# Moving the first gate/up weight sums and the fourth token-tile difference of each block pair from the Vector engine to GpSimd

A Trainium2 kernel in raw Bass, reviewed for correctness before it was run.

## The reference

~~~python
import jax, jax.numpy as jnp
from jax import lax
import numpy as np
D_MODEL = 1024
BATCH = 1
SEQ = 2048
DEPTH = 1
ATTN_HEADS = 8
ATTN_KV_HEADS = 2
ATTN_HEAD_DIM = 64
ATTN_GROUP = ATTN_HEADS // ATTN_KV_HEADS
WINDOW = 128
ATTN_BLOCK = 128
ROT_DIM = ATTN_HEAD_DIM // 4
ROPE_THETA = 500000.0
ATTN_Q_WIDTH = ATTN_HEADS * ATTN_HEAD_DIM
ATTN_KV_WIDTH = ATTN_KV_HEADS * ATTN_HEAD_DIM
DN_HEADS = 4
DN_KEY_DIM = 128
DN_VAL_DIM = 128
DN_CONV = 4
DN_CHUNK = 64
DN_K_WIDTH = DN_HEADS * DN_KEY_DIM
DN_V_WIDTH = DN_HEADS * DN_VAL_DIM
DN_CONV_DIM = 2 * DN_K_WIDTH + DN_V_WIDTH
MIX_WIDTH = ATTN_Q_WIDTH + DN_V_WIDTH
FFN_HIDDEN = ((-(-8 * D_MODEL // 3) + 255) // 256) * 256
NORM_EPS = 1e-6
IN_SPLIT_SIZES = (ATTN_Q_WIDTH, ATTN_KV_WIDTH, ATTN_KV_WIDTH, DN_CONV_DIM,
                  DN_HEADS, DN_HEADS, DN_V_WIDTH, D_MODEL, D_MODEL)
IN_WIDTH = sum(IN_SPLIT_SIZES)
kernel_name = "hybrid_swa_sink_gdn_swiglu_adaln"
F32 = jnp.float32
def rms_norm(x, gain):
    xf = x.astype(F32)
    y = xf * lax.rsqrt(jnp.mean(xf * xf, axis=-1, keepdims=True) + NORM_EPS)
    return (y * gain.astype(F32)).astype(x.dtype)
def l2_norm(x):
    return x * lax.rsqrt(jnp.sum(x * x, axis=-1, keepdims=True) + NORM_EPS)
def modulate(h, shift, scale):
    return h * (1 + scale[:, None, :]) + shift[:, None, :]
def partial_rope(x, cos, sin):
    half = ROT_DIM // 2
    x1 = x[..., :half].astype(F32)
    x2 = x[..., half:ROT_DIM].astype(F32)
    rot = jnp.concatenate([x1 * cos - x2 * sin, x2 * cos + x1 * sin], axis=-1)
    return jnp.concatenate([rot.astype(x.dtype), x[..., ROT_DIM:]], axis=-1)
def sliding_window_attention(q, k, v, sinks):
    B, S = q.shape[0], q.shape[1]
    nb = S // ATTN_BLOCK
    qb = q.astype(F32).reshape(B, nb, ATTN_BLOCK, ATTN_KV_HEADS, ATTN_GROUP, ATTN_HEAD_DIM)
    def with_prev(t):
        tb = t.astype(F32).reshape(B, nb, ATTN_BLOCK, ATTN_KV_HEADS, ATTN_HEAD_DIM)
        prev = jnp.pad(tb, ((0, 0), (1, 0), (0, 0), (0, 0), (0, 0)))[:, :-1]
        return jnp.concatenate([prev, tb], axis=2)
    kb = with_prev(k)
    vb = with_prev(v)
    s = jnp.einsum('bnqhgd,bnkhd->bnhgqk', qb, kb) * (ATTN_HEAD_DIM ** -0.5)
    qi = jnp.arange(ATTN_BLOCK)[:, None] + ATTN_BLOCK
    kj = jnp.arange(2 * ATTN_BLOCK)[None, :]
    dist = qi - kj
    band = (dist >= 0) & (dist < WINDOW)
    key_pos = jnp.arange(nb)[:, None] * ATTN_BLOCK + kj - ATTN_BLOCK
    valid = band[None] & (key_pos >= 0)[:, None, :]
    s = jnp.where(valid[None, :, None, None], s, -jnp.inf)
    sink = sinks.astype(F32).reshape(ATTN_KV_HEADS, ATTN_GROUP)[None, None, :, :, None, None]
    m = jnp.maximum(jnp.max(s, axis=-1, keepdims=True), sink)
    p = jnp.exp(s - m)
    probs = p / (jnp.sum(p, axis=-1, keepdims=True) + jnp.exp(sink - m))
    o = jnp.einsum('bnhgqk,bnkhd->bnqhgd', probs, vb)
    return o.reshape(B, S, ATTN_Q_WIDTH)
def causal_short_conv(x, w):
    y = lax.conv_general_dilated(x, w, window_strides=(1,), padding=[(DN_CONV - 1, 0)],
                                 dimension_numbers=('NWC', 'WIO', 'NWC'),
                                 feature_group_count=x.shape[-1])
    return jax.nn.silu(y)
def gated_delta_rule(q, k, v, g, beta):
    B, S, H, dk = q.shape
    dv = v.shape[-1]
    n = S // DN_CHUNK
    C = DN_CHUNK
    def chunk(t):
        return t.reshape(B, n, C, H, -1).transpose(0, 1, 3, 2, 4)
    q = chunk(q) * (dk ** -0.5)
    k = chunk(k)
    v = chunk(v)
    g = g.reshape(B, n, C, H).transpose(0, 1, 3, 2)
    beta = beta.reshape(B, n, C, H).transpose(0, 1, 3, 2)
    gc = jnp.cumsum(g, axis=-1)
    incl = jnp.tril(jnp.ones((C, C), dtype=bool))
    strict = jnp.tril(jnp.ones((C, C), dtype=bool), -1)
    decay = jnp.exp(jnp.where(incl, gc[..., :, None] - gc[..., None, :], -jnp.inf))
    kb = k * beta[..., None]
    L = jnp.where(strict, jnp.einsum('bnhid,bnhjd->bnhij', kb, k) * decay, 0.0)
    eye = jnp.eye(C, dtype=F32)
    T = lax.linalg.triangular_solve(L + eye, jnp.broadcast_to(eye, L.shape), left_side=True,
                                    lower=True, unit_diagonal=True)
    u = jnp.einsum('bnhij,bnhjd->bnhid', T, v * beta[..., None])
    w = jnp.einsum('bnhij,bnhjd->bnhid', T, kb * jnp.exp(gc)[..., None])
    a_intra = jnp.einsum('bnhid,bnhjd->bnhij', q, k) * decay
    q_dec = q * jnp.exp(gc)[..., None]
    g_last = gc[..., -1:]
    k_dec = k * jnp.exp(g_last - gc)[..., None]
    chunk_decay = jnp.exp(g_last[..., 0])
    def step(state, xs):
        u_c, w_c, q_c, k_c, a_c, d_c = xs
        v_new = u_c - jnp.einsum('bhcd,bhde->bhce', w_c, state)
        o_c = (jnp.einsum('bhcd,bhde->bhce', q_c, state)
               + jnp.einsum('bhij,bhje->bhie', a_c, v_new))
        state = state * d_c[..., None, None] + jnp.einsum('bhcd,bhce->bhde', k_c, v_new)
        return state, o_c
    xs = (jnp.moveaxis(u, 1, 0), jnp.moveaxis(w, 1, 0), jnp.moveaxis(q_dec, 1, 0),
          jnp.moveaxis(k_dec, 1, 0), jnp.moveaxis(a_intra, 1, 0), jnp.moveaxis(chunk_decay, 1, 0))
    state0 = jnp.zeros((B, H, dk, dv), dtype=F32)
    _, o = lax.scan(step, state0, xs)
    return o.transpose(1, 0, 3, 2, 4).reshape(B, S, H, dv)
def token_mixers(h, positions, w_in, conv_w, q_norm_g, k_norm_g, sinks, a_log, dt_bias,
                 dn_norm_g, w_branch, w_out):
    B, S, _ = h.shape
    split_idx = np.cumsum(IN_SPLIT_SIZES)[:-1].tolist()
    proj = h @ w_in
    aq, ak, av, dn_qkv, dn_b, dn_a, dn_z, gate_a, gate_d = jnp.split(proj, split_idx, axis=-1)
    aq = rms_norm(aq.reshape(B, S, ATTN_HEADS, ATTN_HEAD_DIM), q_norm_g)
    ak = rms_norm(ak.reshape(B, S, ATTN_KV_HEADS, ATTN_HEAD_DIM), k_norm_g)
    av = av.reshape(B, S, ATTN_KV_HEADS, ATTN_HEAD_DIM)
    inv_freq = ROPE_THETA ** (-jnp.arange(0, ROT_DIM, 2, dtype=F32) / ROT_DIM)
    ang = positions.astype(F32)[..., None] * inv_freq
    cos = jnp.cos(ang)[:, :, None, :]
    sin = jnp.sin(ang)[:, :, None, :]
    aq = partial_rope(aq, cos, sin)
    ak = partial_rope(ak, cos, sin)
    o_attn = sliding_window_attention(aq, ak, av, sinks)
    qkv = causal_short_conv(dn_qkv, conv_w)
    dq, dk_, dv_ = jnp.split(qkv, [DN_K_WIDTH, 2 * DN_K_WIDTH], axis=-1)
    dq = l2_norm(dq.reshape(B, S, DN_HEADS, DN_KEY_DIM).astype(F32))
    dk_ = l2_norm(dk_.reshape(B, S, DN_HEADS, DN_KEY_DIM).astype(F32))
    dv_ = dv_.reshape(B, S, DN_HEADS, DN_VAL_DIM).astype(F32)
    beta = jax.nn.sigmoid(dn_b.astype(F32))
    g = -jnp.exp(a_log.astype(F32)) * jax.nn.softplus(dn_a.astype(F32) + dt_bias.astype(F32))
    o_dn = gated_delta_rule(dq, dk_, dv_, g, beta)
    o_dn = rms_norm(o_dn, dn_norm_g) * jax.nn.silu(
        dn_z.astype(F32).reshape(B, S, DN_HEADS, DN_VAL_DIM))
    o_dn = o_dn.reshape(B, S, DN_V_WIDTH)
    y_attn = o_attn.astype(h.dtype) @ w_branch[:ATTN_Q_WIDTH]
    y_dn = o_dn.astype(h.dtype) @ w_branch[ATTN_Q_WIDTH:]
    merged = jax.nn.sigmoid(gate_a) * y_attn + jax.nn.sigmoid(gate_d) * y_dn
    return merged @ w_out
def swiglu(h, w_gate_up, w_down):
    gate, up = jnp.split(h @ w_gate_up, 2, axis=-1)
    return (jax.nn.silu(gate) * up) @ w_down
def setup_inputs(seed: int = 0) -> dict:
    key = jax.random.key(seed)
    ks = jax.random.split(key, 24)
    D = D_MODEL
    def nrm(k, shape, fan_in):
        return jax.random.normal(k, shape, F32) * (fan_in ** -0.5)
    def gain(k, shape):
        return 1.0 + 0.02 * jax.random.normal(k, shape, F32)
    x = jax.random.normal(ks[0], (BATCH, SEQ, D), F32)
    c = jax.random.normal(ks[1], (BATCH, D), F32)
    offset = jax.random.randint(ks[2], (BATCH, 1), 0, 4096, dtype=jnp.int32)
    positions = offset + jnp.arange(SEQ, dtype=jnp.int32)[None, :]
    dt = jnp.exp(jax.random.uniform(ks[13], (DEPTH, DN_HEADS), F32,
                                    jnp.log(0.001), jnp.log(0.1)))
    return {
        "x": x,
        "c": c,
        "positions": positions,
        "ada_w": nrm(ks[3], (DEPTH, D, 6 * D), D),
        "ada_b": 0.01 * jax.random.normal(ks[4], (DEPTH, 6 * D), F32),
        "norm1_g": gain(ks[5], (DEPTH, D)),
        "w_in": nrm(ks[6], (DEPTH, D, IN_WIDTH), D),
        "conv_w": nrm(ks[7], (DEPTH, DN_CONV, 1, DN_CONV_DIM), DN_CONV),
        "q_norm_g": gain(ks[8], (DEPTH, ATTN_HEAD_DIM)),
        "k_norm_g": gain(ks[9], (DEPTH, ATTN_HEAD_DIM)),
        "sinks": 0.5 * jax.random.normal(ks[10], (DEPTH, ATTN_HEADS), F32),
        "a_log": jnp.log(jax.random.uniform(ks[11], (DEPTH, DN_HEADS), F32, 1.0, 16.0)),
        "dt_bias": dt + jnp.log(-jnp.expm1(-dt)),
        "dn_norm_g": gain(ks[12], (DEPTH, DN_VAL_DIM)),
        "w_branch": nrm(ks[14], (DEPTH, MIX_WIDTH, D), ATTN_Q_WIDTH),
        "w_out": nrm(ks[15], (DEPTH, D, D), D),
        "norm2_g": gain(ks[16], (DEPTH, D)),
        "w_gate_up": nrm(ks[17], (DEPTH, D, 2 * FFN_HIDDEN), D),
        "w_down": nrm(ks[18], (DEPTH, FFN_HIDDEN, D), FFN_HIDDEN),
    }
def reference(x, c, positions, ada_w, ada_b, norm1_g, w_in, conv_w, q_norm_g, k_norm_g,
              sinks, a_log, dt_bias, dn_norm_g, w_branch, w_out, norm2_g, w_gate_up, w_down):
    cond = jax.nn.silu(c)
    for l in range(DEPTH):
        mod = cond @ ada_w[l] + ada_b[l]
        shift1, scale1, gate1, shift2, scale2, gate2 = jnp.split(mod, 6, axis=-1)
        h = modulate(rms_norm(x, norm1_g[l]), shift1, scale1)
        x = x + gate1[:, None, :] * token_mixers(
            h, positions, w_in[l], conv_w[l], q_norm_g[l], k_norm_g[l], sinks[l], a_log[l],
            dt_bias[l], dn_norm_g[l], w_branch[l], w_out[l])
        h = modulate(rms_norm(x, norm2_g[l]), shift2, scale2)
        x = x + gate2[:, None, :] * swiglu(h, w_gate_up[l], w_down[l])
    return x
_drawn_inputs = setup_inputs
def setup_inputs(seed=0):
    import zlib
    import numpy as np
    out = dict(_drawn_inputs(seed))
    spreads = {}
    factors = {'ada_b': 3.852,
     'norm1_g': 6.297,
     'q_norm_g': 36.043,
     'k_norm_g': 33.046,
     'sinks': 200.0,
     'dn_norm_g': 22.564,
     'norm2_g': 15.323}
    for name, (base, spread) in spreads.items():
        noise = np.random.default_rng([zlib.crc32(name.encode()), seed]).standard_normal(out[name].shape)
        drawn = base * np.exp(spread * noise) if base else spread * noise
        out[name] = __import__('jax').numpy.asarray(drawn.astype(out[name].dtype))
    for name, factor in factors.items():
        out[name] = (out[name] * factor).astype(out[name].dtype)
    return out
~~~

## The kernel before

This version passed the check below.

Parts that the change does not touch are left out, as marked.

~~~python
import concourse.bass as bass
from concourse import mybir
import numpy as np
P = 128
D = 1024
SEQ = 2048
HEADS, KV_HEADS, HEAD_DIM = 8, 2, 64
GROUP = HEADS // KV_HEADS
ROT = HEAD_DIM // 4
THETA = 500000.0
DN_HEADS, DN_DIM, TAPS = 4, 128, 4
FFN = 2816
EPS = 1e-6
KD = D // P
BLK = 512
NB = SEQ // BLK
NT = BLK // P
QKW = (HEADS + KV_HEADS) * HEAD_DIM
ATW = QKW + KV_HEADS * HEAD_DIM
DNT = 3 * DN_HEADS
NFT = FFN // P
NPAIR = NFT // 2
HALO = TAPS - 1
PAIRS = tuple(i + GROUP * a for i in range(GROUP) for a in range(KV_HEADS))
BASE = 32
NBASE = P // BASE
NC = NT * DN_HEADS
GROUPS = P // 32
GCK = 32 + NC
C_DN = ATW
C_BA = C_DN + DNT * P
C_Z = C_BA + 2 * DN_HEADS
C_GA = C_Z + DN_HEADS * DN_DIM
C_GD = C_GA + D
U_DN = 0
U_AT = U_DN + DNT
U_Z = U_AT + 2 * (ATW // 256)
U_GATE = U_Z + 4
U_BRANCH = U_GATE + 2 * KD
U_OUT = U_BRANCH + KD
U_PER = U_OUT + 8
RING = 3
assert U_PER % RING == 0
UW = 1024
J_BA = 0
J_DN = J_BA + 2
J_AT = J_DN + DNT
J_Z = J_AT + 2 * 3
J_GATE = J_Z + 4
J_BRANCH = J_GATE + 2 * KD
J_OUT = J_BRANCH + 2 * KD
J_PER = J_OUT + 8
assert J_PER % 4 == 0
LAST = NB - 1
N_OPEN, N_DOWN = 0, 4
N_NEXT = (1, 2, 5, 6)
N_OUT = {1: 3, 3: 7}
NORMS = 8
# ... lines 59 to 64 left out
SQUARE_AT = {2: (0,), 3: (1,), 4: (2,), 5: (3,), 6: (4, 5), 7: (6, 7)}
SCALE_AT = {2: (0,), 3: (1, 2), 4: (3, 4), 5: (5, 6), 6: (7,)}
def j_dn(c):
    return J_DN + c if c >= 2 else c
J_BOTH = J_BA + 2
# ... lines 70 to 81 left out
UNITS, BANKS = sequence()
# ... lines 83 to 94 left out
LAST_USE, HALVES = last_uses()
ADA_FIRST, ADA_TURNS = 4, 12
ADA_PIECE = (2, 0, 3, 1) + tuple(range(4, 12))
ADA_ROWS = (0, 1, 2, 3)
ADA_SUMS = (4, 5, 6, 7, 8, 9, 10, 11)
ADA_BUFFER = (0, 1, 2, 3, 0, 1, 0, 1, 0, 1, 0, 1)
ADA_LANDED = (16, 16, 16, 16, 48, 48, 80, 80, 112, 112, 144, 144)
ADA_BANK = (2, 3, 2, 3, 2, 2, 2, 2, 2, 2, 2, 2)
ADA_ISSUE = {4: (0,), 6: (1,), 18: (2,), 20: (3,)}
# ... lines 104 to 111 left out
GATE_ORDER = gate_order()
GATE_AT = {step: n for n, step in enumerate(GATE_ORDER)}
N_GATE = len(GATE_ORDER)
DOWN_PRODUCTS = (1, 2, 6, 5, 7, 3, 4)
DOWN_ORDER = [(p, kk) for p in DOWN_PRODUCTS for kk in range(NPAIR)]
N_DOWN_STEPS = len(DOWN_ORDER)
N_STEPS = N_GATE + N_DOWN_STEPS
assert N_GATE == 7 * NFT and N_STEPS == 231
SUMMED = [p in (3, 5, 6, 7) for _, p in GATE_ORDER] + [p in (3, 6, 7) for p, _ in DOWN_ORDER]
N_SUMS = sum(SUMMED)
PARTS, W_AHEAD, T_RING = 6, 3, 5
HIDDEN_AT = {1: 0, 2: 1, 3: 2, 5: 3, 6: 4, 7: 5, 4: 6}
FW = 512
# ... lines 125 to 139 left out
ACT_TASKS, SUM_TASKS = act_tasks(), sum_tasks()
# ... lines 141 to 145 left out
def layer_program(nc, x, cond, pos, ada_w, ada_bc, g1, g2, qkg, sinks, a_log, dt_bias, conv_w,
                  dn_g, w_ba_cols, wstream, wgate, wdown, out):
    fp32, fp32r, i8, i32 = mybir.dt.float32, mybir.dt.float32r, mybir.dt.int8, mybir.dt.int32
    ALU, ACT, AX = mybir.AluOpType, mybir.ActivationFunctionType, mybir.AxisListType
# ... lines 150 to 206 left out
    HW = [P, DN_HEADS, P]
# ... lines 208 to 249 left out
    WQ = NPAIR * FW * 4
# ... lines 251 to 272 left out
    fw_hi = [at(f"fw_hi{k}", [P, FW], fp32r, place_hi + 2048 * k)[0] for k in range(PARTS)]
    fw_lo = [at(f"fw_lo{k}", [P, FW], fp32r, place_lo + 2048 * k)[0] for k in range(PARTS)]
    ident = sb("ident", [P, P])
    tri = sb("tri", [P, P])
# ... lines 277 to 311 left out
    TH = [P, NT, DN_HEADS]
# ... lines 313 to 322 left out
    d_bias = sb("d_bias", [P, 4])
    w_sa1 = sb("w_sa1", [P, FW])
    w_sa = (w_sa0, w_sa1)
    NPOS = SEQ // P
    pos_i, o = at("pos_i", [P, NPOS], i32, place_pos)
# ... lines 328 to 331 left out
    park_nt, park_at, park_kd, park_vr, image_t, image_u = [
        nc.dram_tensor(f"scratch_{n}", (P, NC, P), fp32, kind="Internal").ap()
        for n in ("nt", "at", "kd", "vr", "t", "u")]
    park_x = [nc.dram_tensor(f"scratch_x{b}", (P, KD, BLK), fp32, kind="Internal").ap() for b in range(NB)]
    park_t = [nc.dram_tensor(f"scratch_hid{k}", (NPAIR, P, 7, BLK), fp32, kind="Internal").ap() for k in range(NB // 2)]
    gb = nc.alloc_psum_tensor("gb", [P, 4 * 512], fp32)
    mb = nc.alloc_psum_tensor("mb", [P, 4 * 512], fp32)
# ... lines 339 to 366 left out
    def sig(name, per, before=0):
        return Signal(nc.alloc_semaphore(name), per, before)
    w_loaded = [nc.alloc_semaphore(f"w_loaded{s}") for s in range(RING)]
# ... lines 370 to 375 left out
    def root_of(which):
        return mb[:, 0:512] if which in N_OUT.values() else mb[:, 512:1024]
    def gate_raw(b, v):
        return raw_last if v % 4 == 3 else w_raw[(U_PER * (b + 1) + v % 4) % RING]
    def part_slot(b, n):
        r = n + W_AHEAD
        return 2 * ((U_PER * (b + 1) + r // 2 - 1) % RING) + r % 2
    def raw_slot(m):
        return (m + 1) % 6
    def weight_part(b, n):
        if n < N_GATE:
            i, p = GATE_ORDER[n]
            if p in (1, 2):
                return gate_raw(b, 2 * i)[:, (p - 1) * FW:p * FW]
            if p == 4:
                return gate_raw(b, 2 * i + 1)[:, FW:2 * FW]
            return (w_sa if p in (5, 3) else w_sb)[i % 2][:, :]
        p, kk = DOWN_ORDER[n - N_GATE]
        if p in (1, 2, 4):
# ... lines 395 to 404 left out
    a_evac, v_evac = nc.alloc_semaphore("a_evac"), nc.alloc_semaphore("v_evac")
# ... lines 406 to 408 left out
    n_added, n_stat, n_ms, n_pow, n_spread = [
        nc.alloc_semaphore(f"n_{s}") for s in ("added", "stat", "ms", "pow", "spread")]
    x_loaded = nc.alloc_semaphore("x_loaded")
# ... lines 412 to 425 left out
        sig(s, NT) for s in ("tok_turned", "d_sq", "d_ssq", "d_root", "vr_ready", "kd_ready", "masked", "gram", "decays",
                             "f_ready", "q_decayed")]
    parked = [sig(f"parked{k}", 128) for k in range(2)]
    gathered, imaged_t, imaged_u, first_t, first_u = [
        sig(s, 16 * NBASE) for s in ("gathered", "imaged_t", "imaged_u", "first_t", "first_u")]
    begun, inverted, transposed = sig("begun", 1), sig("inverted", 1), sig("transposed", 1)
    summed = sig("summed", 2 * NT)
    tri_loaded = [sig(f"tri_loaded{k}", 96) for k in range(2)]
    vr_loaded, ak_loaded = sig("vr_loaded", 64), sig("ak_loaded", 128)
    x_prod, x_ready, y_prod, t_merged, ks_prod, r_ready, x2_prod, x2_ready, up_prod, u_merged = [
        sig(s, NT) for s in ("x_prod", "x_ready", "y_prod", "t_merged", "ks_prod", "r_ready", "x2_prod", "x2_ready",
                             "up_prod", "u_merged")]
    z_prod, v_ready, kv_prod, s_ready = (sig("z_prod", NT), sig("v_ready", NT), sig("kv_prod", NT), sig("s_ready", NT, 1))
    o_sq, o_ssq, o_rstd, o_ready, o_turned, dn_saved = [
        sig(s, NT) for s in ("o_sq", "o_ssq", "o_rstd", "o_ready", "o_turned", "dn_saved")]
    oT_high, oT_ready = sig("oT_high", 2), sig("oT_ready", 2)
    gate_open, mg_full, mg_high, mg_ready = [sig(s, KD) for s in ("gate_open", "mg_full", "mg_high", "mg_ready")]
    p_sum, p_high, p_ready, p_used = (sig("p_sum", N_SUMS), sig("p_high", N_STEPS), sig("p_ready", N_STEPS),
                                      sig("p_used", N_STEPS))
    gate_acts, gate_sums = sig("gate_acts", len(ACT_TASKS)), sig("gate_sums", len(SUM_TASKS))
    spill_ready = sig("spill_ready", NPAIR)
    tk_raw, tk_high, tk_ready = sig("tk_raw", 12), sig("tk_high", 20), sig("tk_ready", 20)
    raw_in = [nc.alloc_semaphore(f"raw_in{k}") for k in range(6)]
    slots = [sum(raw_slot(step) == k for step in range(N_DOWN_STEPS)) for k in range(6)]
    gate_loads = [16 * (2 * NFT // 4) if k < 4 else 0 for k in range(6)]
    f_loaded = [Signal(raw_in[k], gate_loads[k] + 16 * slots[k]) for k in range(4)]
    t_loaded = [Signal(raw_in[k], gate_loads[k] + 16 * slots[k], gate_loads[k]) for k in range(6)]
    t_high, t_ready = sig("t_high", N_DOWN_STEPS), sig("t_ready", N_DOWN_STEPS)
    d_evac, d_last = sig("d_evac", 28), sig("d_last", 3)
    consts_in, cond_in, pool_set, pos_in, picks_set, picks_summed, w_ba_in = [
        nc.alloc_semaphore(s) for s in ("consts_in", "cond_in", "pool_set", "pos_in", "picks_set", "picks_summed", "w_ba_in")]
    ada_in = [nc.alloc_semaphore(f"ada_in{k}") for k in range(4)]
    c_silu, ada_rows, ada_kept, ada_done, ada_prod, ada_read, ang_done, sin_done, nea_exp = [
        nc.alloc_semaphore(s) for s in ("c_silu", "ada_rows", "ada_kept", "ada_done", "ada_prod", "ada_read", "ang_done",
                                        "sin_done", "nea_exp")]
    zeroed = nc.alloc_semaphore("zeroed")
    ada_half = [nc.alloc_semaphore(f"ada_half{k}") for k in range(4)]
    x_half = nc.alloc_semaphore("x_half")
    alone = nc.alloc_semaphore("alone")
    N_CONSTS, N_COND = 6, 4
    wq_first = [Signal(ada_half[k], 16, 16) for k in range(3)]
    wq_in = {1: Signal(ada_half[3], 48, 16), 2: Signal(x_half, 48, 16), 3: Signal(pos_in, 48, 16)}
    xd_in = [Signal(ada_in[k], 16, (144, 144, 16, 16)[k]) for k in range(4)]
# ... lines 469 to 476 left out
    with nc.Block() as block:
        @block.sync
        def _(sp):
# ... lines 480 to 494 left out
            load_piece(0)
            sp.dma_start(xs[:, first_half, :], x_t[0, :, first_half, :]).then_inc(x_half, 16)
            sp.dma_start(xs[:, last_half, :], x_t[0, :, last_half, :]).then_inc(x_loaded, 16)
            load_piece(1)
            load_unit_at_once(0)
# ... lines 500 to 508 left out
            def load_later(turn):
                former = [t for t in range(turn) if ADA_BUFFER[t] == ADA_BUFFER[turn]]
                if former and former[-1] in ADA_ROWS:
                    sp.wait_ge(ada_rows, ADA_ROWS.index(former[-1]) + 1)
                elif former:
                    sp.wait_ge(ada_done, ADA_SUMS.index(former[-1]) + 1)
                if turn in (8, 9):
# ... lines 516 to 566 left out
            for b in range(NB):
                for u in range(U_PER):
# ... lines 569 to 599 left out
                    if u in (U_BRANCH + 3, U_BRANCH + 4):
# ... lines 601 to 605 left out
                        for k in (0, 2):
                            part = slice(4 * (u - U_BRANCH - 3) + k, 4 * (u - U_BRANCH - 3) + k + 2)
                            sp.dma_start(xs[:, part, :], source[:, part, :]).then_inc(x_loaded, 16)
                    if b == 0 and u == U_DN + 9:
                        clear_images()
# ... lines 611 to 617 left out
                def load_raw(v):
                    sp.dma_start(gate_raw(b, v)[:, :], wgate[v]).then_inc(f_loaded[v % 4].sem, 16)
                for i in range(NFT):
                    for v in (2 * i, 2 * i + 1):
                        if v < 3:
                            sp.wait_ge(w_ready.sem, w_ready.at(b, U_OUT + 6 + v))
                        elif v == 3:
                            sp.wait_ge(dn_saved.sem, dn_saved.at(b, NT))
                        else:
                            sp.wait_ge(p_ready.sem, p_ready.at(be, GATE_AT[i - 2, 4 if v % 2 else 7] + 1))
                        load_raw(v)
                    if i % 2 and i >= 3:
# ... lines 630 to 641 left out
                def load_residual(k):
                    side, first = ((0, 0), (1, 0), (1, 4), (0, 4))[k]
                    part = slice(first, first + 4)
                    sp.dma_start(xd[:, side, part, :], park_x[b - 1 + side][:, part, :]).then_inc(xd_in[k].sem, 16)
                sp.wait_ge(p_used.sem, p_used.at(be, GATE_AT[NFT - 1, 1] + 1))
                load_down(0, 0)
                sp.wait_ge(p_ready.sem, p_ready.at(be, GATE_AT[NFT - 2, 4] + 1))
                for step in range(N_DOWN_STEPS):
                    if step == 0:
                        sp.wait_ge(spilled.sem, spilled.at(be, 16 * (NPAIR - 1)))
                    if step == 2:
                        sp.wait_ge(p_used.sem, p_used.at(be, GATE_AT[NFT - 1, 2] + 1))
                        load_down(0, 1)
                    if step == 3:
                        sp.wait_ge(p_ready.sem, p_ready.at(be, N_GATE))
                    if step == NPAIR - 1:
                        sp.wait_ge(spilled.sem, spilled.at(be, 16 * NPAIR))
# ... lines 659 to 675 left out
                    if step == 61 and b < LAST:
                        sp.wait_ge(p_ready.sem, p_ready.at(be, N_GATE + 55))
                        for k in (0, 2, 4, 6):
                            sp.dma_start(xs_d[:, k:k + 2, :], x_t[b + 1, :, k:k + 2, :]).then_inc(x_loaded, 16)
# ... lines 680 to 683 left out
        def _(pool):
            pool.memset(tri[:, :], 1.0)
            pool.memset(gtm[:, :], 1.0)
            pool.memset(ones[:, :], 1.0)
            pool.memset(ident[:, :], 1.0)
            pool.memset(minus_half[:, :], -0.5)
            pool.memset(plus_half[:, :], 0.5)
            pool.memset(minus_one[:, :], -1.0)
            pool.memset(of_32[:, :], 1.0 / 32)
            pool.memset(neg_first[:, :], -1e30)
            pool.memset(m_prev[:, :], 1)
            pool.memset(halo[:, :, :], 0.0)
            pool.memset(state[:, :, :], 0.0)
            pool.memset(v_prev[:, :], 0.0)
            pool.memset(kT[1][:, :], 0.0)
            pool.drain()
            def keep(ap, pattern, base, mult, op=ALU.is_ge):
                pool.affine_select(out=ap, in_=ap, compare_op=op, fill=0.0, base=base, pattern=pattern,
                                   channel_multiplier=mult)
            keep(ident[:, :], [[-1, P]], 0, 1, ALU.is_equal)
            keep(tri[:, :], [[1, P]], 0, -1)
            keep(gtm[:, :], [[-1, P]], -1, 1)
            keep(m_prev[:, :], [[1, P]], -1, -1)
            pool.drain().then_inc(pool_set, 1)
            def power(dst, src, width, ready, value, done):
                pool.wait_ge(ready.sem, value)
                pool.tensor_tensor(dst, src, minus_half[:, 0:width], ALU.pow).then_inc(done.sem, 1)
            def norm_power(which):
                pool.wait_ge(n_ms, which + 1)
                pool.tensor_tensor(n_rs[:, :], n_ss[:, :], minus_half[:, 0:NT], ALU.pow).then_inc(n_pow, 1)
            norm_power(N_OPEN)
            for b in range(NB):
                def key_root(t):
                    pool.wait_ge(d_ssq.sem, d_ssq.at(b, t + 1))
                    pool.tensor_tensor(d_rt[:, :], d_ss[:, 4:8], plus_half[:, :], ALU.pow).then_inc(d_root.sem, 1)
                def attention_power(t):
                    power(a_rs[:, :], a_ss[:, :], HEADS + KV_HEADS, at_ssq, at_ssq.at(b, t + 1), at_rstd)
                for t in range(NT):
                    key_root(t)
                def invert_sum(t, g):
                    a_sum = a_sm[:, 4 * g:4 * g + 4]
                    pool.wait_ge(exped.sem, exped.at(b, 2 * t + g + 1))
                    pool.tensor_tensor(a_sum, a_sum, minus_one[:, :], ALU.pow).then_inc(summed.sem, 1)
                def out_power(c):
                    power(o_rs[:, :], o_ss[:, :], DN_HEADS, o_ssq, o_ssq.at(b, c + 1), o_rstd)
                attention_power(0)
                for t in range(NT):
                    invert_sum(t, 0)
                    invert_sum(t, 1)
                    if t < 2:
                        attention_power(t + 1)
                    if t == 1:
                        attention_power(3)
                    if t >= 2:
                        out_power(t - 2)
                for c in (2, 3):
                    out_power(c)
                norm_power(N_NEXT[b])
                if b % 2:
                    norm_power(N_OUT[b])
                if b == 1:
                    norm_power(N_DOWN)
        @block.scalar
        def _(act):
            act.wait_ge(cond_in, 16 * N_COND)
            act.activation(cs[:, :], cs[:, :], ACT.Silu).then_inc(c_silu, 1)
            def unit_used(b, u):
                g = b * U_PER + u
                if g >= 0:
                    which, n = LAST_USE[g]
                    signal = full if which == "full" else half_done
                    act.wait_ge(signal.sem, signal.at(0, n))
            def split(b, u):
                s = slot(b, u)
                if b * U_PER + u >= NB * U_PER:
                    return
                act.wait_ge(w_loaded[s], 16 * ((b * U_PER + u) // RING + 1))
                unit_used(b, u - RING)
                if b == 2 and u < RING:
                    act.wait_ge(p_used.sem, p_used.at(0, (229, 231, 227)[u]))
                act.activation(w_hi[s][:, :], w_raw[s][:, :], ACT.Copy).then_inc(w_high.sem, 1)
            def norm_squares(which, k, x_tile):
# ... lines 766 to 772 left out
            def norm_high(which, k):
                mod, source = (1, xs[:, k, :]) if which in (2, 6) else (0, nf[:, k % 2, :])
                act.wait_ge(n_scaled.sem, n_scaled.at(which, k + 1))
                act.activation(h_hi[:, k, :], source, ACT.Identity, bias=mod_b[:, mod, k:k + 1]).then_inc(n_high.sem, 1)
# ... lines 777 to 780 left out
            def high(b, n):
# ... lines 782 to 786 left out
                if n < N_GATE:
                    i, p = GATE_ORDER[n]
                    if p in (1, 4):
                        v = 2 * i + (p == 4)
                        act.wait_ge(f_loaded[v % 4].sem, f_loaded[v % 4].at(be, 16 * (v // 4 + 1)))
                else:
                    p, kk = DOWN_ORDER[n - N_GATE]
                    if p == 1:
                        if kk in (0, 2, 6):
                            act.wait_ge(wq_first[(0, 2, 6).index(kk)].sem, wq_first[(0, 2, 6).index(kk)].at(be, 16))
                    elif kk == 0 and p in (2, 4):
                        act.wait_ge(wq_in[1 if p == 2 else 3].sem, wq_in[1 if p == 2 else 3].at(be, 48))
                if SUMMED[n]:
                    act.wait_ge(p_sum.sem, p_sum.at(be, sums_upto(n)))
                act.activation(fw_hi[part_slot(b, n)][:, :], weight_part(b, n), ACT.Copy).then_inc(p_high.sem, 1)
            def token_high(b, step):
                be, k = b // 2, raw_slot(step)
                act.wait_ge(t_loaded[k].sem, t_loaded[k].at(be, 16 * (step // 6 + 1)))
                if step < T_RING:
                    act.wait_ge(p_used.sem, p_used.at(be, GATE_AT[NFT - 1, 6 if step < 2 else 3] + 1))
                else:
                    act.wait_ge(p_used.sem, p_used.at(be, N_GATE + step - T_RING + 1))
                act.activation(td_hi[step % T_RING][:, :], td_raw[k][:, :], ACT.Copy).then_inc(t_high.sem, 1)
            def keep_product(be, i, p):
                k, kept, taken = {1: (0, "snap1", "c11"), 5: (1, "snap5", "c22"), 6: (2, "snap2", "c12")}[p]
                act.wait_ge(p_used.sem, p_used.at(be, GATE_AT[i, p] + 1))
                if i >= 2:
                    act.wait_ge(gate_sums.sem, gate_sums.at(be, SUM_TASKS[i - 2, taken]))
                act.activation(snap[k][i % 2][:, :], bank_of(i, p), ACT.Copy).then_inc(gate_acts.sem, 1)
            def open_gate(be, i, side):
                act.wait_ge(gate_sums.sem, gate_sums.at(be, SUM_TASKS[i, ("c11", "c12")[side]]))
                act.activation(c_sum[side][i % 2][:, :], c_sum[side][i % 2][:, :], ACT.Silu).then_inc(gate_acts.sem, 1)
            def after_step(b, n):
                i, p = GATE_ORDER[n]
                if p in (1, 5, 6):
                    keep_product(b // 2, i, p)
                if p == 6:
                    open_gate(b // 2, i, 0)
                if p == 7:
                    open_gate(b // 2, i, 1)
            def tile_high(be, which, k):
                raw = {5: k + 1, 6: 5 + k, 2: 8, 3: 8, 4: 9 + k}[which]
                act.wait_ge(tk_raw.sem, tk_raw.at(be, raw))
                if which in (2, 6, 3):
                    hi, source = {2: (b22_hi, x1[:, 4 + k, :]), 6: (t2_hi, xs[:, k, :]), 3: (t3_hi, x1[:, k, :])}[which]
                    bias = d_bias[:, k:k + 1] if which == 3 else mod_b[:, 1, 4 + k:5 + k]
                    act.activation(hi[:, k, :], source, ACT.Identity, bias=bias).then_inc(tk_high.sem, 1)
                else:
                    hi, source = {5: (t1_hi, t_tmp[k % 2][:, :]), 4: (t4_hi, xs[:, 4 + k, :])}[which]
                    act.activation(hi[:, k, :], source, ACT.Copy).then_inc(tk_high.sem, 1)
            def store_quarter(b, k):
                be = b // 2
                side, first, done = ((0, 0, 8), (1, 0, 24), (1, 4, 20), (0, 4, 28))[k]
                for c in range(2):
                    part = slice(first + 2 * c, first + 2 * c + 2)
                    act.wait_ge(d_evac.sem, d_evac.at(be, done - 2 + 2 * c))
                    act.dma_start(out_t[b - 1 + side, :, part, :], xd[:, side, part, :]).then_inc(out_stored[k].sem, 16)
            act.wait_ge(pool_set, 1)
            act.activation(ident_r[:, :], ident[:, :], ACT.Copy)
            act.activation(above[:, :], gtm[:, :], ACT.Copy, scale=-1e30)
            act.wait_ge(picks_summed, 1)
            act.activation(rows_of[:, :, :], of_tile[0:GCK, 0, :].unsqueeze(2).to_broadcast([GCK, NT, P]), ACT.Copy
                           ).then_inc(picks_set, 1)
            def keep_rows(turn):
                act.wait_ge(ada_rows, ADA_ROWS.index(turn) + 1)
# ... lines 852 to 856 left out
            for k in range(KD):
                if k == 4:
                    act.wait_ge(x_loaded, 16)
                norm_squares(N_OPEN, k, xs[:, k, :])
            act.wait_ge(ang_done, 2)
            act.activation(sinb[:, :, :], ang_r[:, :, :], ACT.Sin).then_inc(sin_done, 1)
# ... lines 863 to 1180 left out
        def _(dve):
            TWO_PI = 2 * np.pi
            T1, T2 = 6.25, 17.0 / 512.0
            T3 = TWO_PI - T1 - T2
            HALF = ROT // 2
            freq = (np.float32(THETA) ** (-np.arange(0, ROT, 2, dtype=np.float32) / np.float32(ROT))).astype(np.float32)
            MAGIC = float(1.5 * 2 ** 23)
# ... lines 1188 to 1232 left out
            def norm_low(which, k):
                mod, source = (1, xs[:, k, :]) if which in (2, 6) else (0, nf[:, k % 2, :])
                dve.wait_ge(n_high.sem, n_high.at(rank_of(which), k + 1))
                dve.scalar_tensor_tensor(h_lo[:, k, :], source, mod_b[:, mod, k:k + 1], h_hi[:, k, :].bitcast(fp32),
                                         ALU.add, ALU.subtract).then_inc(n_ready.sem, 1)
            dve.wait_ge(pool_set, 1)
            dve.memset(g_wide[:, :], 0.0)
# ... lines 1240 to 1309 left out
            def low(b, n):
                be, k = b // 2, part_slot(b, n)
                dve.wait_ge(p_high.sem, p_high.at(be, n + 1))
                dve.tensor_tensor(fw_lo[k][:, :], weight_part(b, n), fw_hi[k][:, :].bitcast(fp32), ALU.subtract
                                  ).then_inc(p_ready.sem, 1)
            def weight_sum(b, n):
                be = b // 2
                if not SUMMED[n]:
# ... lines 1318 to 1320 left out
                if n < N_GATE:
                    i, p = GATE_ORDER[n]
                    gate, up = gate_raw(b, 2 * i), gate_raw(b, 2 * i + 1)
                    if p == 5:
                        v = 2 * i + 1
                        dve.wait_ge(f_loaded[v % 4].sem, f_loaded[v % 4].at(be, 16 * (v // 4 + 1)))
                        last = dve.tensor_tensor(out, up[:, 0:FW], up[:, FW:], ALU.add)
                    elif p == 6:
# ... lines 1329 to 1333 left out
                else:
# ... lines 1335 to 1346 left out
                    else:
                        dve.tensor_tensor(out, a12, a11, ALU.add)
                        dve.drain()
                        last = dve.tensor_tensor(out, out, sd[:, kk, :], ALU.subtract)
                last.then_inc(p_sum.sem, 1)
            def token_low(b, step):
                dve.wait_ge(t_high.sem, t_high.at(b // 2, step + 1))
                k = step % T_RING
                dve.tensor_tensor(td_lo[k][:, :], td_raw[raw_slot(step)][:, :], td_hi[k][:, :].bitcast(fp32), ALU.subtract
                                  ).then_inc(t_ready.sem, 1)
            def tile_low(be, which, k):
                place = (5, 6, 2, 3, 4).index(which)
                dve.wait_ge(tk_high.sem, tk_high.at(be, 4 * place + k + 1))
                if which in (2, 6, 3):
                    lo, hi, source = {2: (b22_lo, b22_hi, x1[:, 4 + k, :]), 6: (t2_lo, t2_hi, xs[:, k, :]),
# ... lines 1362 to 1365 left out
                else:
                    lo, hi, source = {5: (t1_lo, t1_hi, t_tmp[k % 2][:, :]), 4: (t4_lo, t4_hi, xs[:, 4 + k, :])}[which]
                    last = dve.tensor_tensor(lo[:, k, :], source, hi[:, k, :].bitcast(fp32), ALU.subtract)
                last.then_inc(tk_ready.sem, 1)
            def hidden_sums(be, q):
                b11, b21, b22, t1, t2, t3, t4, b12 = [spill[:, k, :] for k in range(8)]
# ... lines 1372 to 1376 left out
                dve.drain()
                dve.tensor_tensor(t4, b21, t2, ALU.subtract).then_inc(spill_ready.sem, 1)
            def add_down(be, p):
                first = 4 * DOWN_PRODUCTS.index(p)
# ... lines 1381 to 1421 left out
            NH = HEADS + KV_HEADS
# ... lines 1423 to 1453 left out
            for b in range(NB):
# ... lines 1455 to 1487 left out
                def gates_4():
                    dve.wait_ge(g_cp.sem, g_cp.at(b, 1))
                    dve.tensor_scalar(g_ngc[:, :, :], gcs[:, 0], -1.0, None, ALU.mult)
                    dve.tensor_tensor(g_r[:, :, :], gcs[:, 1], gcs[:, 0], ALU.subtract).then_inc(g_diff.sem, 1)
                    dve.wait_ge(gc_rows.sem, gc_rows.at(b, 1))
                    dve.tensor_tensor(gc_full[:, :, :], m(2)[0:GCK, 0:1, :].to_broadcast([GCK, DN_HEADS, P]),
# ... lines 1494 to 1722 left out
                dve.wait_ge(oT_high.sem, oT_high.at(b, 1))
                dve.tensor_tensor(oA_lo[:, :, :], oT[:, 0:4, :], oA_hi[:, :, :].bitcast(fp32), ALU.subtract
                                  ).then_inc(oT_ready.sem, 1)
                split_gate(14)
# ... lines 1727 to 1733 left out
                dve.wait_ge(oT_high.sem, oT_high.at(b, 2))
                dve.tensor_tensor(oD_lo[:, :, :], oT[:, 4:8, :], oD_hi[:, :, :].bitcast(fp32), ALU.subtract
                                  ).then_inc(oT_ready.sem, 1)
                for i in range(KD + 1):
# ... lines 1738 to 1747 left out
                    if i:
                        dve.wait_ge(mg_high.sem, mg_high.at(b, i))
                        dve.tensor_tensor(mg_lo[:, i - 1, :], br_m[(i - 1) % 2][:, :], mg_hi[:, i - 1, :].bitcast(fp32),
                                          ALU.subtract).then_inc(mg_ready.sem, 1)
                    for k in SQUARE_AT.get(i - 1, ()):
                        if k:
# ... lines 1754 to 1763 left out
                for i in range(KD):
# ... lines 1765 to 1767 left out
                    if i < KD - 1:
                        while waiting:
                            norm_low(N_NEXT[b], waiting.pop(0))
                        for k in SCALE_AT.get(i, ()):
                            norm_scale(N_NEXT[b], k, xs[:, k, :])
                            waiting.append(k)
                    if b % 2 and i > 1:
                        norm_add(N_OUT[b], i - 1)
                    if i < 5 or (b % 2 == 0 and i < 7):
                        split(b, U_OUT + i + 3)
                    elif b % 2 and i == 5:
                        low(b, 0)
                    elif b % 2 and i == 6:
                        low(b, 1)
                        low(b, 2)
                while waiting:
                    norm_low(N_NEXT[b], waiting.pop(0))
                if b % 2 == 0:
                    continue
                be, which = b // 2, N_OUT[b]
                if b == 1:
                    dve.tensor_tensor(d_bias[:, :], mod_b[:, 1, 4:8], mod_b[:, 1, 0:4], ALU.subtract)
                low(b, 3)
                norm_mean(which)
                weight_sum(b, 4)
                weight_sum(b, 5)
                low(b, 4)
                low(b, 5)
                dve.wait_ge(stored.sem, stored.at(b + 1, 0))
                for k in range(5):
                    if k < 4:
                        norm_scale(which, k, x1[:, k, :])
                        dve.drain()
                        dve.tensor_tensor(t_tmp[k % 2][:, :], x1[:, k, :], xs[:, k, :], ALU.subtract).then_inc(tk_raw.sem, 1)
                    if k:
                        tile_low(be, 5, k - 1)
                weight_sum(b, 6)
                weight_sum(b, 7)
                low(b, 6)
                low(b, 7)
                for k in range(5):
                    if k < 4:
                        norm_scale(which, 4 + k, x1[:, 4 + k, :])
                        dve.drain()
                        dve.tensor_tensor(x1[:, k, :], x1[:, 4 + k, :], x1[:, k, :], ALU.subtract)
                        dve.drain()
                        dve.tensor_tensor(xs[:, k, :], x1[:, k, :], xs[:, k, :], ALU.add).then_inc(tk_raw.sem, 1)
                    if k:
                        tile_low(be, 6, k - 1)
                weight_sum(b, 8)
                weight_sum(b, 9)
                low(b, 8)
                low(b, 9)
                for k in range(4):
                    tile_low(be, 2, k)
                weight_sum(b, 10)
                weight_sum(b, 11)
                low(b, 10)
                low(b, 11)
                for k in range(4):
                    tile_low(be, 3, k)
                low(b, 12)
                low(b, 13)
                for k in range(5):
                    if k < 4:
                        dve.tensor_tensor(xs[:, 4 + k, :], xs[:, 4 + k, :], xs[:, k, :], ALU.subtract).then_inc(tk_raw.sem, 1)
                    if k:
                        tile_low(be, 4, k - 1)
                for n in (2, 3, 8, 9, 10, 11):
                    after_step(b, n)
                weight_sum(b, 15)
                seen = 12
                for n in range(14, N_STEPS):
                    for k in range(seen, n - (PARTS if n < N_GATE else T_RING) + 1):
                        after_step(b, k)
                        seen = k + 1
                    step = n - N_GATE
                    if b < LAST and step == 72:
                        norm_mean(N_DOWN)
                    low(b, n)
                    if step >= 0:
                        token_low(b, step)
                    if n + 2 < N_STEPS:
                        weight_sum(b, n + 2)
                    if b < LAST and 60 < step < 60 + KD:
                        norm_add(N_DOWN, step - 60)
                    if b < LAST and step >= 74:
                        for k in ((0, 1), (2, 3), tuple(range(4, KD + 1)))[step - 74]:
                            if k < KD:
# ... lines 1857 to 1866 left out
        def _(pe):
# ... lines 1868 to 1929 left out
            def free_bank(b, j):
                g = b * J_PER + j - 4
                if b == 2 and j < 4:
                    pe.wait_ge(d_evac.sem, d_evac.at(0, 25 + j))
                elif g >= 0:
                    pe.wait_ge(a_evac if BANKS[g] == "A" else v_evac, emptied(0, g + 1, BANKS[g]))
            def by_feature(b, u, j, hi, lo, kk=range(KD), first=0, count=None):
# ... lines 1937 to 1982 left out
            def gate_bank_free(b, i, p):
                be = b // 2
                if p == 1 and i < 2:
                    pe.wait_ge(s_ready.sem, s_ready.at(b, NT))
                    pe.wait_ge(dn_saved.sem, dn_saved.at(b, NT))
                elif p in (1, 2, 5) and i >= 2:
                    pe.wait_ge(gate_sums.sem, gate_sums.at(be, SUM_TASKS[i - 2, {1: "hid", 2: "c11", 5: "c12"}[p]]))
                elif p in (2, 5):
                    pe.wait_ge(v_evac, emptied(b, J_OUT + (5 if p == 2 else 7) + i, "V"))
                elif p in (6, 3, 7):
                    pe.wait_ge(gate_acts.sem, gate_acts.at(be, ACT_TASKS[i, {6: "snap1", 3: "snap5", 7: "snap2"}[p]]))
                else:
                    pe.wait_ge(gate_sums.sem, gate_sums.at(be, SUM_TASKS[i, "c22"]))
            def gate_product(b, n, k):
                i, p = GATE_ORDER[n]
                if k == 0:
                    pe.wait_ge(p_ready.sem, p_ready.at(b // 2, n + 1))
                    gate_bank_free(b, i, p)
                hi, lo, first = {1: (h_hi, h_lo, 0), 2: (h_hi, h_lo, 4), 3: (b22_hi, b22_lo, 0), 4: (t4_hi, t4_lo, 0),
# ... lines 2002 to 2012 left out
            for b in range(NB):
# ... lines 2014 to 2328 left out
                for place in range(5):
                    for k in range(4):
                        pe.wait_ge(tk_ready.sem, tk_ready.at(be, 4 * place + k + 1))
                        gate_product(b, 4 + 2 * place, k)
                        gate_product(b, 5 + 2 * place, k)
                for n in range(14, N_GATE):
                    if n == N_GATE - 1:
                        pe.wait_ge(p_ready.sem, p_ready.at(be, N_GATE + 1))
                        pe.wait_ge(t_ready.sem, t_ready.at(be, 1))
                        pe.wait_ge(gate_sums.sem, gate_sums.at(be, SUM_TASKS[NFT - 1, "c12"]))
# ... lines 2339 to 2342 left out
                for n in range(N_GATE, N_STEPS):
                    step = n - N_GATE
                    p, kk = DOWN_ORDER[step]
                    pe.wait_ge(p_ready.sem, p_ready.at(be, n + 1))
                    pe.wait_ge(t_ready.sem, t_ready.at(be, step + 1))
                    if kk == 0 and p == 1:
# ... lines 2349 to 2368 left out
def kernel(x, c, positions, ada_w, ada_b, norm1_g, w_in, conv_w, q_norm_g, k_norm_g, sinks, a_log, dt_bias,
# ... lines 2370 to 2414 left out
    for name, a in ins.items():
        a = arr(a)
        arrays[f"in_{name}"] = a
        args.append(nc.dram_tensor(f"in_{name}", a.shape, mybir.dt.from_np(a.dtype), kind="ExternalInput").ap())
    args.append(nc.dram_tensor("out_0", (NB, KD, P, BLK), mybir.dt.float32, kind="ExternalOutput").ap())
# ... lines 2420 to 2423 left out
~~~

## The change

At the start of each FFN pass the Vector engine carries the second-norm scaling, the token tiles, the low halves of the splits and the first eight Strassen-Winograd weight sums. The change gives weight sums 4 to 11 and the four T4 differences to GpSimd, which is idle after `norm_power(N_OUT[b])`. GpSimd signals the sums on the existing `p_sum` and the T4 tiles on a new `t4_raw`. The Vector engine then goes straight from one group of `low` and `tile_low` to the next.

~~~diff
--- before.py
+++ after.py
@@ -443,9 +443,9 @@
     p_sum, p_high, p_ready, p_used = (sig("p_sum", N_SUMS), sig("p_high", N_STEPS), sig("p_ready", N_STEPS),
                                       sig("p_used", N_STEPS))
     gate_acts, gate_sums = sig("gate_acts", len(ACT_TASKS)), sig("gate_sums", len(SUM_TASKS))
     spill_ready = sig("spill_ready", NPAIR)
-    tk_raw, tk_high, tk_ready = sig("tk_raw", 12), sig("tk_high", 20), sig("tk_ready", 20)
+    tk_raw, t4_raw, tk_high, tk_ready = sig("tk_raw", 8), sig("t4_raw", 4), sig("tk_high", 20), sig("tk_ready", 20)
     raw_in = [nc.alloc_semaphore(f"raw_in{k}") for k in range(6)]
     slots = [sum(raw_slot(step) == k for step in range(N_DOWN_STEPS)) for k in range(6)]
     gate_loads = [16 * (2 * NFT // 4) if k < 4 else 0 for k in range(6)]
     f_loaded = [Signal(raw_in[k], gate_loads[k] + 16 * slots[k]) for k in range(4)]
@@ -725,8 +725,37 @@
                     pool.wait_ge(exped.sem, exped.at(b, 2 * t + g + 1))
                     pool.tensor_tensor(a_sum, a_sum, minus_one[:, :], ALU.pow).then_inc(summed.sem, 1)
                 def out_power(c):
                     power(o_rs[:, :], o_ss[:, :], DN_HEADS, o_ssq, o_ssq.at(b, c + 1), o_rstd)
+                def first_sum(b, n):
+                    be = b // 2
+                    i, p = GATE_ORDER[n]
+                    gate, up = gate_raw(b, 2 * i), gate_raw(b, 2 * i + 1)
+                    out = weight_part(b, n)
+                    if p == 5:
+                        v = 2 * i + 1
+                        pool.wait_ge(f_loaded[v % 4].sem, f_loaded[v % 4].at(be, 16 * (v // 4 + 1)))
+                        last = pool.tensor_tensor(out, up[:, 0:FW], up[:, FW:], ALU.add)
+                    elif p == 6:
+                        last = pool.tensor_tensor(out, w_sa[i][:, :], gate[:, 0:FW], ALU.subtract)
+                    elif p == 3:
+                        pool.wait_ge(p_ready.sem, p_ready.at(be, GATE_AT[i, 5] + 1))
+                        last = pool.tensor_tensor(out, gate[:, FW:], w_sb[i][:, :], ALU.subtract)
+                    else:
+                        pool.wait_ge(p_ready.sem, p_ready.at(be, GATE_AT[i, 6] + 1))
+                        last = pool.tensor_tensor(out, gate[:, 0:FW], up[:, 0:FW], ALU.subtract)
+                    last.then_inc(p_sum.sem, 1)
+                def first_sums(b):
+                    be = b // 2
+                    for v in (0, 2):
+                        pool.wait_ge(f_loaded[v].sem, f_loaded[v].at(be, 16))
+                    for n in range(4, 12):
+                        if n in (6, 8, 10):
+                            pool.drain()
+                        first_sum(b, n)
+                    for k in range(4):
+                        pool.wait_ge(tk_raw.sem, tk_raw.at(be, 4 + k + 1))
+                        pool.tensor_tensor(xs[:, 4 + k, :], xs[:, 4 + k, :], xs[:, k, :], ALU.subtract).then_inc(t4_raw.sem, 1)
                 attention_power(0)
                 for t in range(NT):
                     invert_sum(t, 0)
                     invert_sum(t, 1)
@@ -740,8 +769,9 @@
                     out_power(c)
                 norm_power(N_NEXT[b])
                 if b % 2:
                     norm_power(N_OUT[b])
+                    first_sums(b)
                 if b == 1:
                     norm_power(N_DOWN)
         @block.scalar
         def _(act):
@@ -824,10 +854,12 @@
                     open_gate(b // 2, i, 0)
                 if p == 7:
                     open_gate(b // 2, i, 1)
             def tile_high(be, which, k):
-                raw = {5: k + 1, 6: 5 + k, 2: 8, 3: 8, 4: 9 + k}[which]
+                raw = {5: k + 1, 6: 5 + k, 2: 8, 3: 8, 4: 8}[which]
                 act.wait_ge(tk_raw.sem, tk_raw.at(be, raw))
+                if which == 4:
+                    act.wait_ge(t4_raw.sem, t4_raw.at(be, k + 1))
                 if which in (2, 6, 3):
                     hi, source = {2: (b22_hi, x1[:, 4 + k, :]), 6: (t2_hi, xs[:, k, :]), 3: (t3_hi, x1[:, k, :])}[which]
                     bias = d_bias[:, k:k + 1] if which == 3 else mod_b[:, 1, 4 + k:5 + k]
                     act.activation(hi[:, k, :], source, ACT.Identity, bias=bias).then_inc(tk_high.sem, 1)
@@ -1788,10 +1820,8 @@
                 if b == 1:
                     dve.tensor_tensor(d_bias[:, :], mod_b[:, 1, 4:8], mod_b[:, 1, 0:4], ALU.subtract)
                 low(b, 3)
                 norm_mean(which)
-                weight_sum(b, 4)
-                weight_sum(b, 5)
                 low(b, 4)
                 low(b, 5)
                 dve.wait_ge(stored.sem, stored.at(b + 1, 0))
                 for k in range(5):
@@ -1800,10 +1830,8 @@
                         dve.drain()
                         dve.tensor_tensor(t_tmp[k % 2][:, :], x1[:, k, :], xs[:, k, :], ALU.subtract).then_inc(tk_raw.sem, 1)
                     if k:
                         tile_low(be, 5, k - 1)
-                weight_sum(b, 6)
-                weight_sum(b, 7)
                 low(b, 6)
                 low(b, 7)
                 for k in range(5):
                     if k < 4:
@@ -1813,27 +1841,21 @@
                         dve.drain()
                         dve.tensor_tensor(xs[:, k, :], x1[:, k, :], xs[:, k, :], ALU.add).then_inc(tk_raw.sem, 1)
                     if k:
                         tile_low(be, 6, k - 1)
-                weight_sum(b, 8)
-                weight_sum(b, 9)
                 low(b, 8)
                 low(b, 9)
                 for k in range(4):
                     tile_low(be, 2, k)
-                weight_sum(b, 10)
-                weight_sum(b, 11)
                 low(b, 10)
                 low(b, 11)
                 for k in range(4):
                     tile_low(be, 3, k)
                 low(b, 12)
                 low(b, 13)
-                for k in range(5):
-                    if k < 4:
-                        dve.tensor_tensor(xs[:, 4 + k, :], xs[:, 4 + k, :], xs[:, k, :], ALU.subtract).then_inc(tk_raw.sem, 1)
-                    if k:
-                        tile_low(be, 4, k - 1)
+                for k in range(4):
+                    tile_low(be, 4, k)
+                dve.drain()
                 for n in (2, 3, 8, 9, 10, 11):
                     after_step(b, n)
                 weight_sum(b, 15)
                 seen = 12
~~~

## The check

The check is the build for the chip, then a run in the instruction-level simulator with its race detector on. The run must end, and the outputs must be finite and agree with the reference within bounds. The ways it can end:

A. it passes
B. a data race: two accesses to the same memory (SBUF, PSUM or DRAM) that nothing orders, a PSUM bank conflict among them
C. a semaphore race: a wait that different increments can meet, or an increment or clear that is not ordered with a wait and can change what the wait sees
D. deadlock or hang: instructions wait on each other for ever, whether the build finds the cycle, the simulator stops, or the run times out
E. NaN or inf turns up in an output or on the way
F. wrong values: finite, but they differ from the reference by more than the check allows
G. a read of memory that was never written or still holds another tile's data, or an access out of bounds
H. the build refuses the kernel: no space, an operand or instruction that the hardware rules do not allow, or a check of the builder such as low-precision accumulation
I. the chip stops the program with an error

## The review, before the run

**Step numbering.** The PE loop and the old calls put (0,5),(1,5) at steps 4,5 and (·,6) at 6,7. Steps 8,9 are (·,3), 10,11 are (·,7), and 12,13 are p=4, which is not summed. `first_sum` computes up0+up1, S1−A11, A12−S2 and A11−A21, the Winograd S1, S2, S4 and S3. Indexing `w_sa[i]` without `% 2` is fine for i in {0,1}.

**`p_sum`, now incremented by two engines.** Per pair, GpSimd gives 8 increments (steps 4–11). The Vector engine continues from `weight_sum(b, 15)`, so the total stays `N_SUMS`.
- Vector reaches step 15 only after `low(b, 11)`. That waits for `p_high` 12, which ACT gives after `p_sum` ≥ 8, so all eight GpSimd increments come first.
- For b=3, GpSimd starts after `n_ms` of `N_OUT[3]`. Vector raises it after every `low` of the earlier pair, so the old Vector increments and ACT waits are ordered before.

**`tk_raw` and `t4_raw`.** Vector now gives 4+4 = 8 `tk_raw` per pair, matching `sig("tk_raw", 8)`. `t4_raw` gets 4. `tile_high` waits for at most 8, then for `t4_raw` k+1. The GpSimd waits are `tk_raw` 5..8, the four `xs[:, k, :]` writes.

**`w_sa` / `w_sb` on GpSimd.** Drains stand before 6, 8 and 10.
- Step 6 reads the `w_sa` of step 4, and step 8 reads the `w_sb` of step 6. Both are drained.
- Step 8 overwrites `w_sa[0]`. GpSimd's own read at step 6 is drained. ACT's and Vector's reads end before `p_ready` ≥ 5, which it waits for.
- Steps 9, 10 and 11 wait for `p_ready` 6, 7 and 8 in the same way.
- Vector's later write at step 15 follows `low(b, 8)` and all GpSimd reads.

**`gate_raw` loads.** v=0 and v=2 are waited for at the top, v=1 and v=3 in the p=5 branch. v=4 reloads slot 0 after `p_ready` 11, v=6 after 12, v=5 after 13, v=7 after 14. `p_ready` 11 implies `p_sum` 7, so GpSimd's last read of gate 0 is over. The same chain keeps the next DMA increment behind GpSimd's wait on the same semaphore.

**`xs`.** GpSimd overwrites `xs[:, 4+k, :]`. Its last earlier readers are `norm_high` and `norm_low` of `N_NEXT[b]`, both before `n_ms` of `N_OUT`. ACT and Vector read the new value through `t4_raw` and `tk_high`. `xs[:, k, :]` is only read meanwhile. The load at step 61 goes to `xs_d`, a separate buffer.

**Deadlock.** GpSimd 8/9 need `low(4)`/`low(5)`, and these need only sums 4/5. GpSimd 10/11 need `low(6)`/`low(7)`, after the T1 loop. That loop needs `n_pow`, which GpSimd gave before `first_sums`. T4 needs the T2 loop, which needs nothing later from GpSimd. Each sum is available no later in dependency order than before, so ACT's old order still works. `norm_power(N_DOWN)` comes much later.

**Vector drains.** If `weight_sum` held a drain, removing eight calls removes it here. Both scaling loops still drain between dependent operations. `tile_low` is ordered through ACT by `tk_high`, and a drain was added before the `after_step` calls.

**Engine rules and numerics.** All GpSimd operands are fp32 SBUF tiles on 128 partitions, with no PSUM. Add and subtract give the same values as before.

**Least trust.** Sums 6 and 7 may now write `w_sb` right after `norm_mean`, where Vector wrote it after the T1 loop. That loop added waits on `stored`, the PE spread and ACT. If `w_sb` overlays memory live until one of those waits, this races; its placement is not shown. The known users finishing there are x1, the h tiles and the weight parts. The output products are behind `n_stat`, so an overlap is unlikely. One more semaphore is a smaller risk, since several semaphores here are already reused.

A 80%, B 8%, C 3%, D 2%, E 1%, F 2%, G 1%, H 3%, I 0%.

Forecast: A

## The result

The version passed the check. It also gave the right result on a Trainium2 chip.

## An earlier try

An earlier version of this change failed with a data race:

~~~text
RaceCondition: Single-core race (core 0)
WRITE(w_sb0_95) without proper synchronization with prior op READ(w_sb0_95) which is Pool instruction #72, but this WRITE is only synchronized with Pool instructions through #71.
Prior Instruction I-1808 :  PL TensorTensor wait:S[p_ready]>=5 out=[dt.float32@w_sa0_101_set:[[512, 128], [1, 512]]] in=[dt.float32@w_raw0_49_set+512:[[1024, 128], [1, 512]], dt.float32@w_sb0_95_set:[[512, 128], [1, 512]]] op=AluOpType.subtract  update:S[p_sum]++1
Current Instruction I-1812 :  PL TensorTensor wait:S[p_ready]>=7 out=[dt.float32@w_sb0_95_set:[[512, 128], [1, 512]]] in=[dt.float32@w_raw0_49_set:[[1024, 128], [1, 512]], dt.float32@w_raw1_50_set:[[1024, 128], [1, 512]]] op=AluOpType.subtract  update:S[p_sum]++1
~~~

From that version to this one:

~~~diff
--- before.py
+++ after.py
@@ -743,23 +743,23 @@
                     else:
                         pool.wait_ge(p_ready.sem, p_ready.at(be, GATE_AT[i, 6] + 1))
                         last = pool.tensor_tensor(out, gate[:, 0:FW], up[:, 0:FW], ALU.subtract)
                     last.then_inc(p_sum.sem, 1)
                 def first_sums(b):
                     be = b // 2
                     for v in (0, 2):
                         pool.wait_ge(f_loaded[v].sem, f_loaded[v].at(be, 16))
                     for n in range(4, 12):
-                        if n in (6, 8):
+                        if n in (6, 8, 10):
                             pool.drain()
                         first_sum(b, n)
                     for k in range(4):
-                        pool.wait_ge(tk_ready.sem, tk_ready.at(be, 4 + k + 1))
+                        pool.wait_ge(tk_raw.sem, tk_raw.at(be, 4 + k + 1))
                         pool.tensor_tensor(xs[:, 4 + k, :], xs[:, 4 + k, :], xs[:, k, :], ALU.subtract).then_inc(t4_raw.sem, 1)
                 attention_power(0)
                 for t in range(NT):
                     invert_sum(t, 0)
                     invert_sum(t, 1)
                     if t < 2:
                         attention_power(t + 1)
                     if t == 1:
                         attention_power(3)
@@ -1848,18 +1848,19 @@
                     tile_low(be, 2, k)
                 low(b, 10)
                 low(b, 11)
                 for k in range(4):
                     tile_low(be, 3, k)
                 low(b, 12)
                 low(b, 13)
                 for k in range(4):
                     tile_low(be, 4, k)
+                dve.drain()
                 for n in (2, 3, 8, 9, 10, 11):
                     after_step(b, n)
                 weight_sum(b, 15)
                 seen = 12
                 for n in range(14, N_STEPS):
                     for k in range(seen, n - (PARTS if n < N_GATE else T_RING) + 1):
                         after_step(b, k)
                         seen = k + 1
                     step = n - N_GATE
~~~

## Which parts matter

Each of these was run through the same check:

- the change without its part at lines 729 to 744 (from `attention_power(0)`) of the kernel before: deadlocked ("DeadlockException: Deadlock detected! / simulate(): machine quiescent with 20 timeline(s) still parked — deadlock: /   core 0 I-1798: parked on SemWait { wait: SyncWait { sync_type: semaphore, id: 117, ant_name: Some("n_ms"), wait_mode: sem_ge_imm, wait_value: Some(5), wait_reg: None }, receive_overhead_ns: 35 }")
- the change without its part at lines 828 to 830 (from `raw = {5: k + 1, 6: 5 + k, 2: 8, 3: 8, 4: 9 + k}[which]`) of the kernel before: deadlocked ("DeadlockException: Deadlock detected! / simulate(): machine quiescent with 28 timeline(s) still parked — deadlock: /   core 0 I-1825: parked on SemWait { wait: SyncWait { sync_type: semaphore, id: 117, ant_name: Some("n_ms"), wait_mode: sem_ge_imm, wait_value: Some(5), wait_reg: None }, receive_overhead_ns: 35 }")
- the change without its part at lines 1823 to 1835 (from `weight_sum(b, 10)`) of the kernel before: failed with a data race ("RaceCondition: Single-core race (core 0) / WRITE(w_sb0_95) without proper synchronization with prior op READ(w_sb0_95) which is Activation instruction #696, but this WRITE is only synchronized with Activation instructions through #695. / Prior Instruction I-3222 : ACT Activation wait:S[p_sum]>=7 out=[dt.float32r@fw_hi5_189_set:[[512, 128], [1, 512]]] in=[dt.float32@w_sb0_95_set:[[512, 128], [1, 512]], 0, 1, 0] func=ActivationFunctionType.Copy  update:S[p_high]++1")

## Why

**The shared sum buffers on GpSimd.** This was the riskiest place, and the earlier try settles it. In pair 0, step 8 is (0,3). It reads `w_sb[0]`, writes `w_sa[0]` and waits for `p_ready` 5, because step 4 is (0,5). Step 10 is (0,7). It writes `w_sb[0]` and waits for `p_ready` 7. These are I-1808 and I-1812 of the race message.

The wait for 7 means that `low(b, 6)` has finished, so the Activation and Vector readers of the old `w_sb[0]` are done. It says nothing about GpSimd's own read at step 8. The tool says so: the write is "only synchronized with Pool instructions through #71" while the read is "#72".

The passing version has `if n in (6, 8, 10): pool.drain()`. Of the three edits since the earlier try, only the added 10 stands between those two instructions. By the code, the same drain also covers steps 9 and 11 on `w_sb[1]`. The drains before 6 and 8 cover the writes and reads of steps 4 to 7.

**Other engines' reads of those buffers.** Steps 8 to 11 keep `p_ready` waits at 5, 6, 7 and 8, so each overwrite follows the `low` of the value it replaces, and that `low` follows Activation's `high`. The drains could not replace these waits.

The run that kept the old Vector lines 1823 to 1835 shows what a missing order of this kind costs. The read it names has `wait:S[p_sum]>=7`. Steps 4 to 10 are seven sums, so this is Activation's read for step 10. The retained `weight_sum(b, 10)` would write `w_sb[0]` again after GpSimd had already raised `p_sum`. The writing instruction is not printed, so that it was this one is read from the code.

**Counts.** GpSimd raises `p_sum` eight times per pair. Vector's first remaining sum, `weight_sum(b, 15)`, comes after `low(b, 11)`, which Activation's wait on the eighth sum precedes. Without the GpSimd part, no one supplies sums 4 to 11. In code order Vector stops at `low(b, 4)`, before `norm_mean(N_DOWN)` at step 72. GpSimd goes on to `norm_power(N_DOWN)`, whose wait is `which + 1` = 5. That fits the printed `n_ms` wait.

`tk_raw` now counts 8 per pair, four for T1 and four for T2. With `4: 9 + k` left in `tile_high`, Activation would wait for 9 in pair 0, and Vector would then stop in the `tile_low(be, 4, k)` loop. That also lies before step 72, so the same `n_ms` wait is reported.

**T4.** GpSimd waits for `tk_raw` 5 to 8, one for each Vector write of `xs[:, k, :]`. Activation reads the result after `t4_raw`, and Vector after `tk_high`. The separate semaphore matters. If GpSimd's first T4 had raised `tk_raw`, its wait for 6 could pass before Vector wrote `xs[:, 1, :]` (not run).

**Order on GpSimd.** `norm_power(N_OUT[b])` stands before `first_sums(b)`. Reversed, step 10 would wait for `low(b, 6)`, which follows the T1 loop, and that loop needs the power result. These waits would form a cycle (not run).

**Not settled.** No run isolates the added `dve.drain()`. The run that kept the old lines 1823 to 1835 also brought back two sums and the T4 loop. No run isolates the change from `tk_ready` to `tk_raw`. By the code both waits follow the write of `xs[:, k, :]`, and the new one comes earlier.

## On a chip

The version also gave the right result on a Trainium2 chip, but nothing shown says whether the move saved time. The Trainium skill's GPSIMD Engine Reference puts a two-input elementwise add at about half VectorE's speed and says that Vector instructions with two SBUF inputs contend with GpSimd for the SBUF interfaces they share, so the gain has to be measured there.

## The review in hindsight

The forecast was right. What decided it was tracing `w_sa` and `w_sb` step by step on GpSimd ("Drains stand before 6, 8 and 10") together with the `p_sum` and `tk_raw` counts, which the left-out runs bear out.

One gap is in the step that mattered most. The review explains the drains by two read-after-write pairs and, for step 8, by GpSimd's own read at step 6, then says "Steps 9, 10 and 11 wait for `p_ready` 6, 7 and 8 in the same way." It does not name the GpSimd read that the drain before step 10 covers. The earlier try had that `p_ready` wait of 7 and still raced, because step 8 reads `w_sb[0]` and step 10 overwrites it. The `p == 3` branch and the last `else` branch (p = 7) of `first_sum`, with `weight_part`, show this pair. The overlay of `w_sb` named as least trusted raised no report in the passing run.

## What to carry to other kernels

When work moves to another engine, list for every reused buffer the readers on each engine, the new one included. A semaphore that proves the other engines have finished need not cover the new engine's own earlier read, so check what orders that read as well; here it was a drain, between instructions that work on the same partitions. Recount both ends of every semaphore whose producer moved, and remove the old producer in the same edit: a wait left at the old count hung here, and old sums left in place raced.
